# A change to a kernel

A Trainium2 kernel in Tile. Each change is traced through the code before it is run; then its result is given, and at the end why.

## The inputs

From the reference program:

~~~python
D_MODEL = 1024
BATCH = 1
SEQ = 256
DEPTH = 2
GRID_W = 64
BLOCK_Q = 128
EPS = 1e-6
N_BRANCH = 4
A_HEADS = 4
A_DH = 128
A_WIDTH = A_HEADS * A_DH
A_CHUNK = 128
A_CONV = 3
B_HEADS = 8
B_KV = 2
B_DH = 64
B_WIDTH = B_HEADS * B_DH
ROPE_THETA = 10000.0
C_HEADS = 8
C_DH = 64
C_WIDTH = C_HEADS * C_DH
C_WIN_R = 8
C_WIN_C = 16
D_HEADS = 4
D_DH = 64
D_DV = 2 * D_DH
D_WIDTH = D_HEADS * D_DV
D_FF = ((8 * D_MODEL + 3 * 256 - 1) // (3 * 256)) * 256
SPLIT_SIZES = (
    A_WIDTH, A_WIDTH, A_WIDTH, A_WIDTH, 4 * A_HEADS,
    B_WIDTH, B_KV * B_DH, B_KV * B_DH,
    C_WIDTH, C_WIDTH, C_WIDTH,
    2 * D_HEADS * D_DH, 2 * D_HEADS * D_DH, D_WIDTH,
    N_BRANCH * D_MODEL,
)
D_IN = sum(SPLIT_SIZES)
kernel_name = "hybrid_mlstm_gqa_natten_diffattn_encoder"
F32 = jnp.float32
_drawn_inputs = setup_inputs
def setup_inputs(seed: int = 0) -> dict:
    key = jax.random.key(seed)
    ks = jax.random.split(key, 26)
    L = DEPTH
    nrm = lambda k, shape, scale: jax.random.normal(k, shape, F32) * scale
    gain = lambda k, shape: 1.0 + 0.02 * jax.random.normal(k, shape, F32)
    fb = jnp.linspace(3.0, 6.0, A_HEADS, dtype=F32)
    zh = jnp.zeros((A_HEADS,), F32)
    gate_offset = jnp.concatenate([zh, fb, zh, fb])
    return {
        "x": jax.random.normal(ks[0], (BATCH, SEQ, D_MODEL), F32),
        "norm1_g": gain(ks[1], (L, D_MODEL)),
        "w_in": nrm(ks[2], (L, D_MODEL, D_IN), D_MODEL ** -0.5),
        "a_conv_w": nrm(ks[3], (L, A_CONV, 2 * A_WIDTH), A_CONV ** -0.5),
        "a_gate_bias": gate_offset[None] + nrm(ks[4], (L, 4 * A_HEADS), 0.1),
        "a_norm_g": gain(ks[5], (L, A_WIDTH)),
        "b_qnorm_g": gain(ks[6], (L, B_DH)),
        "b_knorm_g": gain(ks[7], (L, B_DH)),
        "c_rpb": nrm(ks[8], (L, C_HEADS, 2 * C_WIN_R - 1, 2 * C_WIN_C - 1), 0.02),
        "d_lambda_q1": nrm(ks[9], (L, D_DH), 0.1),
        "d_lambda_k1": nrm(ks[10], (L, D_DH), 0.1),
        "d_lambda_q2": nrm(ks[11], (L, D_DH), 0.1),
        "d_lambda_k2": nrm(ks[12], (L, D_DH), 0.1),
        "d_subln_g": gain(ks[13], (L, D_DV)),
        "w_up_a": nrm(ks[14], (L, A_WIDTH, D_MODEL), A_WIDTH ** -0.5),
        "w_up_b": nrm(ks[15], (L, B_WIDTH, D_MODEL), B_WIDTH ** -0.5),
        "w_up_c": nrm(ks[16], (L, C_WIDTH, D_MODEL), C_WIDTH ** -0.5),
        "w_up_d": nrm(ks[17], (L, D_WIDTH, D_MODEL), D_WIDTH ** -0.5),
        "w_out": nrm(ks[18], (L, D_MODEL, D_MODEL), D_MODEL ** -0.5),
        "norm2_g": gain(ks[19], (L, D_MODEL)),
        "w_ffn_gate": nrm(ks[20], (L, D_MODEL, D_FF), D_MODEL ** -0.5),
        "w_ffn_up": nrm(ks[21], (L, D_MODEL, D_FF), D_MODEL ** -0.5),
        "w_ffn_down": nrm(ks[22], (L, D_FF, D_MODEL), D_FF ** -0.5),
        "final_g": gain(ks[23], (D_MODEL,)),
    }
def setup_inputs(seed=0):
    import zlib
    import numpy as np
    out = dict(_drawn_inputs(seed))
    spreads = {}
    factors = {'a_norm_g': 6.042,
     'b_qnorm_g': 8.0,
     'b_knorm_g': 8.0,
     'c_rpb': 36.891,
     'd_lambda_q1': 4.439,
     'd_subln_g': 4.54,
     'norm2_g': 3.0,
     'final_g': 8.415}
    for name, (base, spread) in spreads.items():
        noise = np.random.default_rng([zlib.crc32(name.encode()), seed]).standard_normal(out[name].shape)
        drawn = base * np.exp(spread * noise) if base else spread * noise
        out[name] = jnp.asarray(drawn.astype(out[name].dtype))
    for name, factor in factors.items():
        out[name] = (out[name] * factor).astype(out[name].dtype)
    return out
~~~

## The kernel

This version passes the check below. Parts that the changes do not touch are left out, as marked.

~~~python
import math
from contextlib import ExitStack
import numpy as np
import concourse.bass as bass
import concourse.tile as tile
from concourse import mybir
from concourse.masks import make_identity
from concourse._compat import with_exitstack
F32 = mybir.dt.float32
F32R = mybir.dt.float32r
BF16 = mybir.dt.bfloat16
AF = mybir.ActivationFunctionType
ALU = mybir.AluOpType
AX = mybir.AxisListType
L = 2
S = 256
D = 1024
DFF = 2816
NFB = DFF // 256
EPS = 1e-6
NEG = -1e30
DEBUG = False
LIMIT = 3
O_AQ, O_AK, O_AV, O_AO, O_AG = 0, 512, 1024, 1536, 2048
O_BQ, O_BK, O_BV = 2064, 2576, 2704
O_CQ, O_CK, O_CV = 2832, 3344, 3856
O_DQ, O_DK, O_DV = 4368, 4880, 5392
O_GL = 5904
BRANCHES = ("a", "d", "b", "c")
GATE_SLOT = {"a": 0, "b": 1, "c": 2, "d": 3}
P_AGB, P_NG = 0, 16
P_QN, P_QS, P_KN, P_KS = 528, 592, 656, 720
P_L = 784
P_SUB = 1040
P_W = 1168
C_G1, C_G2, C_CONV = 0, 8, 16
C_W = 40
K_COS, K_SIN, K_TRI, K_CM = 0, 128, 256, 640
K_W = 704
def unit_order():
    o = []
    for n in ("aq", "ak", "av", "dq", "dk", "dv", "bq"):
        o += [("in", n, 0), ("in", n, 1)]
    o += [("bkv", 0, 0)]
    for n in ("cq", "ck", "cv", "ao"):
        o += [("in", n, 0), ("in", n, 1)]
    for b in BRANCHES:
        gates = [[("in", "g%s%d" % (b, c), 0), ("in", "g%s%d" % (b, c), 1)] for c in (0, 1)]
        ups = [[("up", b, c)] for c in (0, 1)]
        o += sum([gates[0], ups[0], gates[1], ups[1]] if b == BRANCHES[-1] else gates + ups, [])
    for kh in (0, 1):
        for c in (0, 1):
            o += [("wo", kh, c)]
    for j in range(NFB):
        o += [("gu", j, 0), ("gu", j, 1)]
        if 1 <= j < NFB - 1:
            o += [("dn", j - 1, 0)]
    o += [("dn", NFB - 2, 0), ("dn", NFB - 1, 0)]
    return o
NU = len(unit_order())
class Res:
    def __init__(self, tiles):
        self.free = list(tiles)
        self.pend = []
        self.n = len(tiles)
    def ok(self, n=1):
        return len(self.free) >= n
    def get(self):
        return self.free.pop(0)
    def put(self, *ts):
        self.pend += ts
    def flush(self):
        self.free += self.pend
        self.pend = []
@with_exitstack
def trunk(ctx: ExitStack, tc, x_in, wts, wag, par, parc, cst, dist, t2w, fg, out):
    nc = tc.nc
    V, A, G, T = nc.vector, nc.scalar, nc.gpsimd, nc.tensor
    order = unit_order()
    pool = ctx.enter_context(tc.tile_pool(name="sb", bufs=1))
    psp = ctx.enter_context(tc.tile_pool(name="ps", bufs=1, space=bass.MemoryType.PSUM))
    def sb(name, shape, dt=F32):
        return pool.tile(shape, dt, name=name, tag=name)
    dense = [psp.tile([128, 512], F32, name="pd%d" % i, tag="pd%d" % i) for i in range(3)]
    PS = Res([psp.tile([128, 512], F32, name="pa%d" % i, tag="pa%d" % i) for i in range(5)])
    W2 = Res([sb("w2_%d" % i, [128, 528]) for i in range(7)])
    K4 = Res([sb("k4_%d" % i, [128, 1024]) for i in range(6)])
    QK = Res([sb("qk_%d" % i, [128, 1024]) for i in range(4)])
    VV = Res([sb("vv_%d" % i, [128, 1032]) for i in range(3)])
    YT = Res([sb("yt_%d" % i, [128, 2, 4, S], F32R) for i in range(3)])
    T2 = Res([sb("t2_%d" % i, [128, 2, 384]) for i in range(2)])
    SM = Res([sb("sm_%d" % i, [128, 16]) for i in range(8)])
    everyres = [PS, W2, K4, QK, VV, YT, T2, SM]
    ident = sb("ident", [128, 128])
    make_identity(nc, ident)
    cs = sb("cs", [128, K_W])
    mA = sb("mA", [128, 384])
    alibi = sb("alibi", [128, 4, 384], BF16)
    mhalf = sb("mhalf", [128, 20])
    lnsc = sb("lnsc", [128, 1])
    x = sb("x", [128, 2, D])
    xT = sb("xT", [128, 2, 8, S], F32R)
    acc = sb("acc", [128, 2, D])
    pt = sb("pt", [128, P_W])
    pc2 = [sb("pc%d" % i, [128, C_W]) for i in range(L)]
    rope = sb("rope", [128, 4, 2, 64])
    rowz = sb("rowz", [128, 2, 2, 36])
    iz = sb("iz", [128, 2, 36])
    wagr = sb("wagr", [128, 128])
    wagh = sb("wagh", [128, 128], F32R)
    wagl = sb("wagl", [128, 128], F32R)
    NRAW, NHL = 3, 3
    raw = [sb("raw%d" % i, [128, 1024]) for i in range(NRAW)]
    whi = [sb("whi%d" % i, [128, 2048], F32R) for i in range(NHL)]
    wlo = [sb("wlo%d" % i, [128, 2048], F32R) for i in range(NHL)]
    with tc.manual_schedule():
        tasks = []
        pending = []
        state = {"load": 0, "split": 0.0, "bank": 0, "u": 0, "live": 0}
        total_units = L * NU
        def load_next():
            u = state["load"]
            if u < 2 * total_units:
                nc.sync.dma_start(raw[u % NRAW], wts[u // 2][:, (u % 2) * 1024:(u % 2 + 1) * 1024])
                state["load"] += 1
        def split_half():
            s = state["split"]
            u, h = int(s), int((s - int(s)) * 2)
            if u >= total_units or u >= state["live"] + NHL:
                return
            sl = slice(h * 1024, (h + 1) * 1024)
            r, hi, lo = raw[(2 * u + h) % NRAW], whi[u % NHL], wlo[u % NHL]
            A.activation(hi[:, sl], r, AF.Copy)
            V.tensor_tensor(lo[:, sl], r, hi[:, sl].bitcast(F32), op=ALU.subtract)
            state["split"] = s + 0.5
            load_next()
        def step_tasks(limit):
            n = 0
            for t in list(tasks):
                try:
                    idle = next(t)
                except StopIteration:
                    tasks.remove(t)
                    continue
                if not idle:
                    n += 1
                    if n >= limit:
                        break
            return n
        def flush():
            for r in everyres:
                r.flush()
        def slot(split=True, limit=LIMIT):
            flush()
            now = [p for p in pending if p[0] <= 0]
            rest = [(p[0] - 1, p[1]) for p in pending if p[0] > 0]
            pending[:] = rest
            for _, f in now:
                f()
            step_tasks(limit)
            if split:
                split_half()
        def later(f, d=1):
            pending.append((d, f))
        def until(cond):
            n = 0
            while not cond():
                slot(split=False, limit=8)
                n += 1
                assert n < 400, "stuck"
            if n and DEBUG:
                import traceback
                print("wait", n, "at unit", state["u"], order[(state["u"]) % NU], traceback.extract_stack()[-2].lineno)
        def bank():
            b = dense[state["bank"] % 3]
            state["bank"] += 1
            return b
        def unit(kind, a, b, keep=0):
            u = state["u"]
            state["live"] = u - keep
            assert order[u % NU] == (kind, a, b), (order[u % NU], kind, a, b)
            while state["split"] < u + 1:
                split_half()
            state["u"] = u + 1
            return whi[u % NHL], wlo[u % NHL]
        def mm3(ps, lh, ll, rh, rl, start, stop):
            T.matmul(ps, lh, rh, start=start, stop=False)
            T.matmul(ps, lh, rl, start=False, stop=False)
            T.matmul(ps, ll, rh, start=False, stop=stop)
        def tsl(t):
            return slice(t * 128, (t + 1) * 128)
        def x_ready(half):
            until(lambda: bnd["cnt"] >= 4 * bnd["i"] - 2 + 2 * half)
        def in512(name, evac):
            ps = (bank(), bank())
            for half in (0, 1):
                x_ready(half)
                hi, lo = unit("in", name, half)
                for t in (0, 1):
                    for k in range(4):
                        kt = half * 4 + k
                        w = slice(k * 512, (k + 1) * 512)
                        mm3(ps[t], xT[:, 0, kt, tsl(t)], xT[:, 1, kt, tsl(t)],
                            hi[:, w], lo[:, w], kt == 0, kt == 7)
                    if half == 1:
                        later(lambda t=t: evac(t, ps[t]))
                    slot()
        def split_psum(src, hi, lo):
            A.activation(hi, src, AF.Copy)
            V.tensor_tensor(lo, src, hi.bitcast(F32), op=ALU.subtract)
        def rsq(o, i, n):
            G.tensor_tensor(o, i, mhalf[:, :n], op=ALU.pow)
        xv = x_in.rearrange("(t p) d -> p t d", p=128)
        nc.scalar.dma_start(x[:, :, 0:512], xv[:, :, 0:512])
        load_next()
        nc.scalar.dma_start(pc2[0], parc[0])
        load_next()
        nc.scalar.dma_start(x[:, :, 512:1024], xv[:, :, 512:1024])
        for _ in range(NRAW - 2):
            load_next()
        nc.scalar.dma_start(pc2[1], parc[1])
        nc.gpsimd.dma_start(pt, par[0])
        nc.gpsimd.dma_start(wagr, wag[0])
        nc.gpsimd.dma_start(cs, cst)
        dtile = W2.get()
        nc.gpsimd.dma_start(dtile[:, :384], dist)
        V.memset(mhalf, -0.5)
        V.memset(lnsc, math.log(0.25 * 128 ** -0.5))
        G.memset(rowz, 0.0)
        G.memset(iz, 0.0)
        def tables():
            yield False
            yield False
            V.tensor_scalar(mA, cs[:, K_TRI:K_TRI + 384], -1.0, NEG, op0=ALU.add, op1=ALU.mult)
            yield False
            for h in range(4):
                V.tensor_scalar(alibi[:, h, :], dtile[:, :384], -(2.0 ** (-2.0 * (h + 1))), None, op0=ALU.mult)
            W2.put(dtile)
        stats = [sb("st%d" % i, [128, 12]) for i in range(2)]
        bnd = {"i": 0, "cnt": 0, "sq": 0}
        def boundary_chunk(t, c, gcol, st):
            while not (PS.ok(1) and W2.ok(1)):
                yield True
            p, w = PS.get(), W2.get()
            for k in range(4):
                T.transpose(p[:, k * 128:(k + 1) * 128], x[:, t, c * 512 + k * 128:c * 512 + (k + 1) * 128], ident)
            yield False
            w4 = w[:, :512].rearrange("p (k n) -> p k n", k=4)
            V.tensor_tensor(w4, p.rearrange("p (k n) -> p k n", k=4),
                            gcol[:, 4 * c:4 * c + 4].unsqueeze(2).to_broadcast([128, 4, 128]), op=ALU.mult)
            hi = xT[:, 0, 4 * c:4 * c + 4, tsl(t)]
            lo = xT[:, 1, 4 * c:4 * c + 4, tsl(t)]
            A.activation(hi, w4, AF.Copy)
            V.tensor_tensor(lo, w4, hi.bitcast(F32), op=ALU.subtract)
            PS.put(p)
            bnd["cnt"] += 1
            yield False
            A.activation(w[:, :512], x[:, t, c * 512:(c + 1) * 512], AF.Square,
                         accum_out=st[:, 2 * c + t:2 * c + t + 1])
            W2.put(w)
            bnd["sq"] += 1
            if bnd["sq"] % 4 == 0:
                stat_finish(st)
        def stat_finish(st):
            V.tensor_tensor(st[:, 4:6], st[:, 0:2], st[:, 2:4], op=ALU.add)
            V.tensor_scalar(st[:, 4:6], st[:, 4:6], 1.0 / D, EPS, op0=ALU.mult, op1=ALU.add)
            rsq(st[:, 6:8], st[:, 4:6], 2)
            V.tensor_scalar(st[:, 8:10], st[:, 6:8], 0.5, None, op0=ALU.mult)
            V.tensor_tensor(st[:, 10:12], st[:, 6:8], st[:, 8:10], op=ALU.mult)
        def next_stats():
            st = stats[bnd["i"] % 2]
            bnd["i"] += 1
            return st
        def transposer(src, dst, nt, evac):
            for j in range(0, nt, 2):
# ... lines 276 to 302 left out
        def conv_qk(tok, dst, base, pc):
            for hp in (0, 1):
                while not (PS.ok(1) and W2.ok(3)):
                    yield True
                p, xp, cv, th = PS.get(), W2.get(), W2.get(), W2.get()
# ... lines 308 to 316 left out
                for i in (0, 1):
                    w = C_CONV + 3 * (base + 2 * hp + i)
                    c = cv[:, i * 256:(i + 1) * 256]
                    V.tensor_scalar(c, p[:, i * 256:(i + 1) * 256], pc[:, w + 1:w + 2], None, op0=ALU.mult)
                    V.scalar_tensor_tensor(c, xv[:, i, 0:256], pc[:, w:w + 1], c, op0=ALU.mult, op1=ALU.add)
                    V.scalar_tensor_tensor(c, xv[:, i, 2:258], pc[:, w + 2:w + 3], c, op0=ALU.mult, op1=ALU.add)
# ... lines 323 to 328 left out
                yield False
        def a_gates(st, gps, res):
            while not W2.ok(3):
                yield True
# ... lines 333 to 344 left out
            for t in (0, 1):
                V.scalar_tensor_tensor(g[:, 16 * t:16 * t + 16], p[:, 16 * t:16 * t + 16], st[:, 6 + t:7 + t],
                                       pt[:, P_AGB:P_AGB + 16], op0=ALU.mult, op1=ALU.add)
            PS.put(p)
# ... lines 349 to 354 left out
            mn, ab = w1[:, 48:64], w1[:, 64:80]
            V.tensor_scalar(mn, f, 0.0, None, op0=ALU.min)
            A.activation(ab, f, AF.Abs)
            A.activation(ab, ab, AF.Exp, scale=-1.0)
            yield False
            z, q, pl = w1[:, 80:96], w1[:, 96:112], w1[:, 112:128]
            V.tensor_scalar(z, ab, 2.0, None, op0=ALU.add)
            V.reciprocal(z, z)
            V.tensor_tensor(z, z, ab, op=ALU.mult)
            V.tensor_tensor(q, z, z, op=ALU.mult)
            V.tensor_scalar(pl, q, 1.0 / 17.0, None, op0=ALU.mult)
            for n in (15, 13, 11, 9, 7, 5, 3):
                V.scalar_tensor_tensor(pl, pl, 1.0 / n, q, op0=ALU.add, op1=ALU.mult)
# ... lines 368 to 390 left out
            PS.put(p)
            V.tensor_scalar(w2[0:36, 128:384], ar, 0.0, None, op0=ALU.max)
            a_, b_ = w2, w0
            for i in range(8):
# ... lines 395 to 417 left out
            W2.put(w1)
        def a_main(l, st, B):
            q, k, g = B["q"], B["k"], B["g"]
            while not K4.ok(1):
# ... lines 422 to 509 left out
        def soft_item(B, i, kind, vcols):
# ... lines 511 to 521 left out
            for c in (0, 1):
# ... lines 523 to 527 left out
                else:
                    for qt in (0, 1):
                        off = (1 - qt) * 128
                        bias = B["t2"][i][:, c, off:off + 256] if kind == "c" else alibi[:, i, off:off + 256]
                        V.tensor_tensor_reduce(e[c][:, qt * 256:(qt + 1) * 256], ps[c][:, qt * 256:(qt + 1) * 256],
                                               bias, 1.0, -3e38, ALU.add, ALU.max,
                                               accum_out=mx[:, 2 * c + qt:2 * c + qt + 1])
                    V.tensor_scalar(nm[:, c2], mx[:, c2], -1.0, None, op0=ALU.mult)
                for qt in (0, 1):
                    n = 2 * c + qt
                    q2 = slice(qt * 256, (qt + 1) * 256)
                    A.activation(e[c][:, q2], (ps[c] if kind == "b" else e[c])[:, q2], AF.Exp,
                                 scale=sc[:, qt:qt + 1] if kind == "b" else 1.0,
                                 bias=nm[:, n:n + 1], accum_out=zz[:, n:n + 1])
                PS.put(ps[c])
                if kind != "d":
                    V.reciprocal(rz[:, c2], zz[:, c2])
# ... lines 545 to 547 left out
            if kind == "d":
                V.reciprocal(rz, zz)
                V.tensor_scalar(rz[:, 2:4], rz[:, 2:4], B["nlam"], None, op0=ALU.mult)
                for qt in (0, 1):
                    q2 = slice(qt * 256, (qt + 1) * 256)
                    V.tensor_scalar(e[0][:, q2], e[0][:, q2], rz[:, qt:qt + 1], None, op0=ALU.mult)
                    V.scalar_tensor_tensor(e[0][:, q2], e[1][:, q2], rz[:, 2 + qt:3 + qt], e[0][:, q2],
                                           op0=ALU.mult, op1=ALU.add)
                yield False
            nc_ = 1 if kind == "d" else 2
            while not PS.ok(nc_):
                yield True
            ps = [PS.get() for _ in range(nc_)]
            for c in range(nc_):
                for kt in (0, 1):
                    for qt in (0, 1):
                        T.transpose(ps[c][:, kt * 256 + qt * 128:kt * 256 + (qt + 1) * 128],
                                    e[c][:, qt * 256 + kt * 128:qt * 256 + (kt + 1) * 128], ident)
            yield False
            for c in range(nc_):
                if c == 0:
                    A.activation(e[c][:, 0:512], ps[c], AF.Copy)
                else:
                    V.tensor_copy(e[c][:, 0:512], ps[c])
            PS.put(*ps)
            yield False
            while not PS.ok(1):
# ... lines 575 to 583 left out
            for qt in (0, 1):
# ... lines 585 to 589 left out
                else:
                    A.activation(y[:, 0:64], p[:, qt * 128:qt * 128 + 64], AF.Identity, scale=rz[:, qt:qt + 1])
                    V.tensor_scalar(y[:, 64:128], p[:, 320 + qt * 128:384 + qt * 128], rz[:, 2 + qt:3 + qt], None,
                                    op0=ALU.mult)
            PS.put(p)
            W2.put(*e)
            SM.put(sm)
            B["done"] += 1
        def spawn_items(B, kind, vcols, gate=None):
            for i in range(4):
                if gate is not None:
                    yield from gate(i)
                tasks.append(soft_item(B, i, kind, vcols))
        def new_y(B):
            while not K4.ok(1):
                yield True
            B["yraw"] = K4.get()
            B["y"] = B["yraw"].rearrange("p (t n) -> p t n", t=2)
            B["done"] = 0
        def finish(B):
            yield from y_up(B["y"], lambda yt: B.__setitem__("yt", yt))
            K4.put(B["yraw"])
# ... lines 612 to 619 left out
                def ev(o, i, nm=nm):
                    if nm == "q":
                        A.activation(o, i, AF.Copy, scale=scale)
                    else:
                        V.tensor_copy(o, i)
# ... lines 625 to 627 left out
        def d_main(l, B):
            li = 0.8 - 0.6 * math.exp(-0.3 * l)
            while not SM.ok(2):
                yield True
# ... lines 632 to 641 left out
            V.tensor_tensor(sm[:, 2:3], sm[:, 1:2], sm[:, 0:1], op=ALU.subtract)
            V.tensor_scalar(sm[:, 2:3], sm[:, 2:3], -li, None, op0=ALU.add)
            B["nlam"] = sm[:, 2:3]
            B["ss"] = ss
# ... lines 646 to 669 left out
        def b_main(l, B, bsm):
# ... lines 671 to 690 left out
            for t in (0, 1):
                for (src, nh, ci, si) in ((q3[:, t], 8, 0, 1), (k3[:, t, 0:2], 2, 2, 3)):
# ... lines 693 to 702 left out
                    yield False
            V.tensor_scalar(b20, b20, 0.125, None, op0=ALU.mult)
            W2.put(wa, wb)
            B["sc"] = bsm
# ... lines 707 to 725 left out
            yield from qk_to_T(B, 0.125)
            yield from new_y(B)
            while "v" not in B:
                yield True
            def gate(i):
                while not T2.ok(1):
                    yield True
                t2 = T2.get()
                nc.sync.dma_start(t2, t2w[l, i])
                tv = t2.rearrange("p h (s n) -> p (h s) n", n=64)
                G.tensor_tensor(tv, tv, cs[:, K_CM:K_CM + 64].unsqueeze(1).to_broadcast([128, 12, 64]), op=ALU.add)
                B["t2"][i] = t2
                yield False
            v3 = B["v"][:, 0:1024].rearrange("p (t n) -> p t n", t=2)
            yield from spawn_items(B, "c", lambda kt, i: v3[:, kt, i * 128:(i + 1) * 128], gate)
            while B["done"] < 4:
                yield True
            QK.put(B["q"], B["k"])
            VV.put(B["v"])
            yield from finish(B)
        bsm = sb("bsm", [128, 2, 10])
        mvt = sb("mvt", [128, 16])
        st = next_stats()
        for t in (0, 1):
            tasks.append(boundary_chunk(t, 0, pc2[0][:, C_G1:C_G1 + 8], st))
        until(lambda: bnd["cnt"] == 2)
        for _ in range(2):
            split_half()
        for t in (0, 1):
            tasks.append(boundary_chunk(t, 1, pc2[0][:, C_G1:C_G1 + 8], st))
        tasks.append(tables())
        for l in range(L):
            Bs = {b: {} for b in BRANCHES}
            pc = pc2[l]
            rc = lambda t, st=st: st[:, 6 + t:7 + t]
            rh = lambda t, st=st: st[:, 8 + t:9 + t]
            def tok_evac(B, key, res, st=st):
                until(lambda: res.ok(1))
                tl = res.get()
                left = [2]
                def ev(t, p):
                    A.activation(tl[:, t * 512:(t + 1) * 512], p, AF.Identity, scale=rc(t))
                    left[0] -= 1
                    if left[0] == 0:
                        B[key] = tl
                return ev
            Ba = Bs["a"]
            Ba["mvt"] = mvt
            A.activation(wagh, wagr, AF.Copy)
            V.tensor_tensor(wagl, wagr, wagh.bitcast(F32), op=ALU.subtract)
            in512("aq", tok_evac(Ba, "qt", K4))
            until(lambda: PS.ok(1))
            gps = PS.get()
            for kt in range(8):
                w = slice(16 * kt, 16 * kt + 16)
                mm3(gps[0:16, 0:256], wagh[:, w], wagl[:, w], xT[:, 0, kt, :], xT[:, 1, kt, :], kt == 0, kt == 7)
            Ba["g"] = {}
            def a_flow(l=l, st=st, Ba=Ba, gps=gps):
                for nm, base in (("q", 0), ("k", 4)):
                    while (nm + "t") not in Ba:
# ... lines 786 to 792 left out
                while "v" not in Ba or "m" not in Ba["g"]:
                    yield True
                yield from a_main(l, st, Ba)
            tasks.append(a_gates(st, gps, Ba["g"]))
            tasks.append(a_flow())
            slot()
            in512("ak", tok_evac(Ba, "kt", K4))
            until(lambda: VV.ok(1))
            va = VV.get()
            va4 = va.rearrange("p (t h n) -> p t h n", t=2, h=4)
            G.memset(va.rearrange("p (g n) -> p g n", n=129)[:, :, 128:129], 1.0)
            cnt = [0]
            def ev_av(t, p):
                A.activation(va4[:, t, :, 0:128], p.rearrange("p (h n) -> p h n", h=4), AF.Identity, scale=rc(t))
                cnt[0] += 1
                if cnt[0] == 2:
                    Ba["v"] = va
            in512("av", ev_av)
            tasks.append(d_main(l, Bs["d"]))
            in512("dq", tok_evac(Bs["d"], "qt", K4))
            in512("dk", tok_evac(Bs["d"], "kt", K4))
            in512("dv", tok_evac(Bs["d"], "v", VV))
            Bb = Bs["b"]
            in512("bq", tok_evac(Bb, "qt", K4))
            tasks.append(b_main(l, Bb, bsm))
            until(lambda: VV.ok(1))
            vb = VV.get()
            hi, lo = unit("bkv", 0, 0)
            left = [2]
            def ev_bkv(t, p):
                A.activation(vb[:, t * 256:(t + 1) * 256], p[:, 0:256], AF.Identity, scale=rc(t))
                left[0] -= 1
                if left[0] == 0:
                    Bb["v"] = vb
            for t in (0, 1):
                p = bank()
                for kt in range(8):
                    w = slice(kt * 256, (kt + 1) * 256)
                    mm3(p[:, 0:256], xT[:, 0, kt, tsl(t)], xT[:, 1, kt, tsl(t)], hi[:, w], lo[:, w], kt == 0, kt == 7)
                later(lambda t=t, p=p: ev_bkv(t, p))
                slot()
            tasks.append(c_main(l, Bs["c"]))
            in512("cq", tok_evac(Bs["c"], "qt", K4))
            in512("ck", tok_evac(Bs["c"], "kt", K4))
            in512("cv", tok_evac(Bs["c"], "v", VV))
            until(lambda: K4.ok(1))
            go = K4.get()
            gl_ = [2]
            def ev_ao(t, p):
                o = go[:, t * 512:(t + 1) * 512]
                A.activation(o, p, AF.Tanh, scale=rh(t))
                V.scalar_tensor_tensor(o, o, 1.0, pt[:, P_NG:P_NG + 512], op0=ALU.add, op1=ALU.mult)
                gl_[0] -= 1
                if gl_[0] == 0:
                    Ba["go"] = go
            in512("ao", ev_ao)
            mTs = {}
            def mt_chunk(c):
                while not YT.ok(1):
                    yield True
                m = YT.get()
                for t in (0, 1):
                    while not PS.ok(1):
                        yield True
                    p = PS.get()
                    for k in range(4):
                        T.transpose(p[:, k * 128:(k + 1) * 128],
                                    acc[:, t, c * 512 + k * 128:c * 512 + (k + 1) * 128], ident)
                    yield False
                    p4 = p.rearrange("p (k n) -> p k n", k=4)
                    hi_, lo_ = m[:, 0, :, tsl(t)], m[:, 1, :, tsl(t)]
                    A.activation(hi_, p4, AF.Copy, scale=0.5)
                    V.scalar_tensor_tensor(lo_, p4, 0.5, hi_.bitcast(F32), op0=ALU.mult, op1=ALU.subtract)
                    PS.put(p)
                mTs[c] = m
            for bi, b in enumerate(BRANCHES):
                ths = {}
                def gates_(c, ths=ths, b=b):
                    until(lambda: K4.ok(1))
                    th = ths[c] = K4.get()
                    def ev_g(t, p):
                        A.activation(th[:, t * 512:(t + 1) * 512], p, AF.Tanh, scale=rh(t))
                    in512("g%s%d" % (b, c), ev_g)
                def ups_(c, ths=ths, b=b, bi=bi):
                    until(lambda: "yt" in Bs[b])
                    yt = Bs[b]["yt"]
                    th = ths[c]
                    hi, lo = unit("up", b, c)
                    def ev_u(t, p):
                        g = th[:, t * 512:(t + 1) * 512]
                        a = acc[:, t, c * 512:(c + 1) * 512]
                        if bi == 0:
                            V.scalar_tensor_tensor(a, g, 1.0, p, op0=ALU.add, op1=ALU.mult)
                        else:
                            V.scalar_tensor_tensor(g, g, 1.0, p, op0=ALU.add, op1=ALU.mult)
                            (G if bi < 3 else V).tensor_tensor(a, a, g, op=ALU.add)
                        if t == 1:
                            K4.put(th)
                            if bi == 3:
                                tasks.append(mt_chunk(c))
                    for t in (0, 1):
                        p = bank()
                        for k in range(4):
                            w = slice(k * 512, (k + 1) * 512)
                            mm3(p, yt[:, 0, k, tsl(t)], yt[:, 1, k, tsl(t)], hi[:, w], lo[:, w], k == 0, k == 3)
                        later(lambda t=t, p=p: ev_u(t, p))
                        slot()
                    if c == 1:
                        YT.put(yt)
                if bi == 3:
                    gates_(0), ups_(0), gates_(1), ups_(1)
                else:
                    gates_(0), gates_(1), ups_(0), ups_(1)
            st2 = next_stats()
            until(lambda: 0 in mTs and PS.ok(4))
            oacc = {(t, c): PS.get() for c in (0, 1) for t in (0, 1)}
            def resid(t, c, p, gcol, st_):
                V.tensor_tensor(x[:, t, c * 512:(c + 1) * 512], x[:, t, c * 512:(c + 1) * 512], p, op=ALU.add)
                PS.put(p)
                later(lambda: tasks.insert(0, boundary_chunk(t, c, gcol, st_) if gcol is not None
                                           else final_chunk(t, c, st_)), 0)
            for kh in (0, 1):
                until(lambda: kh in mTs)
                m = mTs[kh]
                for c in (0, 1):
                    hi, lo = unit("wo", kh, c)
                    for t in (0, 1):
                        for k in range(4):
                            w = slice(k * 512, (k + 1) * 512)
                            mm3(oacc[t, c], m[:, 0, k, tsl(t)], m[:, 1, k, tsl(t)], hi[:, w], lo[:, w],
                                kh == 0 and k == 0, kh == 1 and k == 3)
                        if kh == 1:
                            later(lambda t=t, c=c: resid(t, c, oacc[t, c], pc[:, C_G2:C_G2 + 8], st2), 0)
                        slot()
                YT.put(m)
            hTs = {}
            dacc = {}
            def ffn_chunk(j, ps):
                while not (W2.ok(2) and YT.ok(1)):
                    yield True
                th, h, hT = W2.get(), W2.get(), YT.get()
                for t in (0, 1):
                    a_ = th[:, t * 256:(t + 1) * 256]
                    b_ = h[:, t * 256:(t + 1) * 256]
                    A.activation(a_, ps[t][:, 0:256], AF.Tanh, scale=st2[:, 8 + t:9 + t])
                    V.scalar_tensor_tensor(a_, a_, 1.0, ps[t][:, 0:256], op0=ALU.add, op1=ALU.mult)
                    V.scalar_tensor_tensor(b_, ps[t][:, 256:512], st2[:, 10 + t:11 + t], a_, op0=ALU.mult, op1=ALU.mult)
                    yield False
                while not PS.ok(1):
                    yield True
                p = PS.get()
                for t in (0, 1):
                    for k in (0, 1):
                        T.transpose(p[:, k * 256 + t * 128:k * 256 + (t + 1) * 128],
                                    h[:, t * 256 + k * 128:t * 256 + (k + 1) * 128], ident)
                yield False
                split_psum(p.rearrange("p (k n) -> p k n", k=2), hT[:, 0, 0:2, :], hT[:, 1, 0:2, :])
                PS.put(p)
                W2.put(th, h)
                hTs[j] = hT
            def ffn_gu(j):
                ps = (bank(), bank())
                for half in (0, 1):
                    x_ready(half)
                    hi, lo = unit("gu", j, half)
                    for t in (0, 1):
                        for k in range(4):
                            kt = half * 4 + k
                            w = slice(k * 512, (k + 1) * 512)
                            mm3(ps[t], xT[:, 0, kt, tsl(t)], xT[:, 1, kt, tsl(t)], hi[:, w], lo[:, w],
                                kt == 0, kt == 7)
                        if half == 1 and t == 0:
                            later(lambda: tasks.insert(0, ffn_chunk(j, ps)))
                        slot()
            def dn_mm(j, t, cc, hi, lo):
                hr = hTs[j]
                for k in (0, 1):
                    hh, hl = hr[:, 0, k, tsl(t)], hr[:, 1, k, tsl(t)]
                    first, last = j == 0 and k == 0, j == NFB - 1 and k == 1
                    for c in cc:
                        w = slice(k * 1024 + c * 512, k * 1024 + (c + 1) * 512)
                        mm3(dacc[t, c], hh, hl, hi[:, w], lo[:, w], first, last)
            def ffn_dn(j):
                until(lambda: j in hTs)
                if not dacc:
                    until(lambda: PS.ok(4))
                    for c in (0, 1):
                        for t in (0, 1):
                            dacc[t, c] = PS.get()
                hi, lo = unit("dn", j, 0)
                for t in (0, 1):
                    dn_mm(j, t, (0, 1), hi, lo)
                    slot()
                YT.put(hTs[j])
            for j in range(NFB):
                ffn_gu(j)
                if 1 <= j < NFB - 1:
                    ffn_dn(j - 1)
            last = l == L - 1
            st = next_stats()
            if not last:
                nc.scalar.dma_start(pt, par[l + 1])
                nc.scalar.dma_start(wagr, wag[l + 1])
                gcol = pc2[l + 1][:, C_G1:C_G1 + 8]
            else:
                until(lambda: K4.ok(1))
                fgt = K4.get()
                nc.scalar.dma_start(fgt, fg.to_broadcast([128, D]))
                gcol = None
            def final_chunk(t, c, st_):
                xs = x[:, t, c * 512:(c + 1) * 512]
                while not W2.ok(1):
                    yield True
                w = W2.get()
                A.activation(w[:, :512], xs, AF.Square, accum_out=st_[:, 2 * c + t:2 * c + t + 1])
                W2.put(w)
                V.tensor_tensor(xs, xs, fgt[:, c * 512:(c + 1) * 512], op=ALU.mult)
                if c == 1:
                    V.tensor_tensor(st_[:, 4 + t:5 + t], st_[:, t:t + 1], st_[:, 2 + t:3 + t], op=ALU.add)
                    V.tensor_scalar(st_[:, 4 + t:5 + t], st_[:, 4 + t:5 + t], 1.0 / D, EPS, op0=ALU.mult, op1=ALU.add)
                    rsq(st_[:, 6 + t:7 + t], st_[:, 4 + t:5 + t], 1)
                    V.tensor_scalar(xs, xs, st_[:, 6 + t:7 + t], None, op0=ALU.mult)
                    nc.sync.dma_start(out[t * 128:(t + 1) * 128, 512:1024], xs)
                    x0 = x[:, t, 0:512]
                    A.activation(x0, x0, AF.Identity, scale=st_[:, 6 + t:7 + t])
                    nc.scalar.dma_start(out[t * 128:(t + 1) * 128, 0:512], x0)
                yield False
            j0, j1 = NFB - 2, NFB - 1
            until(lambda: j0 in hTs)
            w0 = unit("dn", j0, 0)
            w1 = unit("dn", j1, 0, 1)
            for c in (0, 1):
                for t in (0, 1):
                    dn_mm(j0, t, (c,), *w0)
                    until(lambda: j1 in hTs)
                    dn_mm(j1, t, (c,), *w1)
                    later(lambda t=t, c=c: resid(t, c, dacc[t, c], gcol, st), 0)
                    slot()
            YT.put(hTs[j0], hTs[j1])
            if last:
                until(lambda: not tasks and not pending)
def _layout(inp):
    f = {k: np.asarray(v) for k, v in inp.items()}
    dperm = np.concatenate([np.arange(0, 16), np.arange(32, 48), np.arange(16, 32), np.arange(48, 64)])
    swap = np.concatenate([dperm[32:], dperm[:32]])
    bh = (0, 4, 1, 5, 2, 6, 3, 7)
    bq = np.concatenate([O_BQ + 64 * h + dperm for h in bh])
    bk = np.concatenate([O_BK + 64 * h + dperm for h in range(2)])
    ydperm = np.concatenate([64 * h + np.arange(64) for h in bh])
    dcols = np.concatenate([np.concatenate([c * 256 + h * 64 + np.arange(64) for c in (0, 1)]) for h in range(4)])
    r512 = np.arange(512)
    cols = {"aq": O_AQ + r512, "ak": O_AK + r512, "av": O_AV + r512, "ao": O_AO + r512,
            "bq": bq, "cq": O_CQ + r512, "ck": O_CK + r512, "cv": O_CV + r512,
            "dq": O_DQ + dcols, "dk": O_DK + dcols, "dv": O_DV + r512}
    for b in BRANCHES:
        for c in (0, 1):
            cols["g%s%d" % (b, c)] = O_GL + GATE_SLOT[b] * D + c * 512 + r512
    bkv = np.concatenate([bk, O_BV + np.arange(128)])
    wts = np.empty((L * NU, 128, 2048), np.float32)
    u = 0
    for l in range(L):
        w_in = f["w_in"][l]
        ups = {b: f["w_up_" + b][l] for b in BRANCHES}
        ups["b"] = ups["b"][ydperm]
        for kind, a, b in unit_order():
            if kind == "in":
                m = w_in[b * 512:(b + 1) * 512][:, cols[a]].reshape(4, 128, 512)
            elif kind == "bkv":
                m = w_in[:, bkv].reshape(8, 128, 256)
            elif kind == "up":
                m = ups[a][:, b * 512:(b + 1) * 512].reshape(4, 128, 512)
            elif kind == "wo":
                m = f["w_out"][l][a * 512:(a + 1) * 512, b * 512:(b + 1) * 512].reshape(4, 128, 512)
            elif kind == "gu":
                r, c = slice(b * 512, (b + 1) * 512), slice(a * 256, (a + 1) * 256)
                m = np.concatenate([f["w_ffn_gate"][l][r, c], f["w_ffn_up"][l][r, c]], axis=1).reshape(4, 128, 512)
            else:
                m = f["w_ffn_down"][l][a * 256:(a + 1) * 256].reshape(2, 128, 1024)
            wts[u] = m.transpose(1, 0, 2).reshape(128, 2048)
            u += 1
    wag = np.stack([f["w_in"][l][:, O_AG:O_AG + 16].reshape(8, 128, 16).transpose(1, 0, 2).reshape(128, 128)
                    for l in range(L)])
    par = np.empty((L, 128, P_W), np.float32)
    parc = np.empty((L, 128, C_W), np.float32)
    for l in range(L):
        row = np.concatenate([
            f["a_gate_bias"][l], f["a_norm_g"][l],
            f["b_qnorm_g"][l][dperm], f["b_qnorm_g"][l][swap], f["b_knorm_g"][l][dperm], f["b_knorm_g"][l][swap],
            f["d_lambda_q1"][l], f["d_lambda_k1"][l], f["d_lambda_q2"][l], f["d_lambda_k2"][l],
            f["d_subln_g"][l]])
        par[l] = row
        parc[l, :, C_G1:C_G2] = f["norm1_g"][l].reshape(8, 128).T
        parc[l, :, C_G2:C_CONV] = f["norm2_g"][l].reshape(8, 128).T
        parc[l, :, C_CONV:] = f["a_conv_w"][l].reshape(3, 8, 128).transpose(2, 1, 0).reshape(128, 24)
    p = np.arange(128)
    ri = np.arange(6)[None, :] - 2 - (p // 64)[:, None] + 7
    ci = np.clip(np.arange(64)[None, :] - (p % 64)[:, None] + 15, 0, 30)
    t2w = f["c_rpb"][:, :, ri[:, :, None], ci[:, None, :]]
    t2w = t2w.reshape(L, 4, 2, 128, 384).transpose(0, 1, 3, 2, 4)
    return {"x": f["x"].reshape(S, D), "wts": wts, "wag": wag, "par": par, "parc": parc, "t2w": t2w,
            "fg": f["final_g"].reshape(1, D), **_consts()}
def _consts():
    p = np.arange(128)
    t = np.arange(S)
    inv = (np.float32(10000.0) ** (-np.arange(16, dtype=np.float32) / np.float32(16))).astype(np.float32)
    ang = np.concatenate([(t // 64).astype(np.float32)[:, None] * inv, (t % 64).astype(np.float32)[:, None] * inv], 1)
    c, s = np.cos(ang).astype(np.float32), np.sin(ang).astype(np.float32)
    cst = np.zeros((128, K_W), np.float32)
    cst[:, K_COS:K_COS + 128] = np.concatenate([c, c], 1).reshape(2, 128, 64).transpose(1, 0, 2).reshape(128, 128)
    cst[:, K_SIN:K_SIN + 128] = np.concatenate([-s, s], 1).reshape(2, 128, 64).transpose(1, 0, 2).reshape(128, 128)
    cst[:, K_TRI:K_TRI + 128] = p[:, None] <= p[None, :]
    cst[:, K_TRI + 128:K_TRI + 256] = 1.0
    cst[:, K_TRI + 256:K_TRI + 384] = p[:, None] >= p[None, :]
    col = p % 64
    w0 = np.clip(col - 8, 0, 48)
    kc = np.arange(64)
    cst[:, K_CM:K_CM + 64] = np.where((kc[None] >= w0[:, None]) & (kc[None] < w0[:, None] + 16), 0.0, NEG)
    dist = np.abs(p[:, None] + 128 - np.arange(384)[None, :]).astype(np.float32)
    return {"cst": cst, "dist": dist}
_INS = ["x", "wts", "wag", "par", "parc", "cst", "dist", "t2w", "fg"]
def kernel(**inputs):
# ... lines 1114 to 1116 left out
    data = _layout(inputs)
    nc = _bacc.Bacc("TRN2", target_bir_lowering=False, num_devices=1)
    arrays, args = {}, []
    for name in _INS:
        a = np.ascontiguousarray(data[name])
        arrays["in_%s_dram" % name] = a
        args.append(nc.dram_tensor("in_%s_dram" % name, a.shape, mybir.dt.from_np(a.dtype), kind="ExternalInput").ap())
    args.append(nc.dram_tensor("out_0_dram", (S, D), F32, kind="ExternalOutput").ap())
    with _tile.TileContext(nc) as tc:
        trunk(tc, *args)
    r = _run(nc, [arrays], core_ids=[0])
    return r.results[0]["out_0_dram"].reshape(1, S, D)
~~~

## The check

Each version is built for the chip and then run in the instruction-level simulator with its race detector on. The run must end, and the outputs must be finite and agree with the reference within bounds. A version can fail by a data race, a semaphore race, a deadlock, NaN or inf, wrong values, a read of memory that it has not written, or a refusal by the build. The simulator fills memory that was never written with NaN and refuses most reads of bytes that still belong to an earlier tile. Tile gives a tile its slot at its first write; tiles of one tag take their slots in the order in which the code first writes them, while other ready work may be reordered; a deadlock over slots is found when the kernel is built. The race detector takes semaphore waits and drains, with what follows from them, as order. Queue order serves between TensorE's matmuls and transposes, except in the row-tile case below; on another engine it does not order a compute instruction's write after an earlier compute instruction's read, whatever the distance. It also counts as data races, when nothing orders them, two engines on one PSUM bank and 32-partition quadrant, reads included; two matmuls from different row tiles of one tiling mode into one bank and quadrant; and two Pool instructions in which different Q7 cores both read or both write the same 16 partitions, the cores being counted from each operand's start partition. A wait on an engine's compute instruction covers its earlier compute instructions. Most reads of SBUF or PSUM bytes last written under another tensor's name are refused, padding included.

## Change 1, to the kernel above

~~~diff
--- before.py
+++ after.py
@@ -20,7 +20,7 @@
 EPS = 1e-6
 NEG = -1e30
 DEBUG = False
-LIMIT = 3
+LIMIT, SLOT, FILL, SPLIT_FIRST = 4, 2.6, 0.8, True
 O_AQ, O_AK, O_AV, O_AO, O_AG = 0, 512, 1024, 1536, 2048
 O_BQ, O_BK, O_BV = 2064, 2576, 2704
 O_CQ, O_CK, O_CV = 2832, 3344, 3856
@@ -72,10 +72,26 @@
     def flush(self):
         self.free += self.pend
         self.pend = []
+class Meter:
+    def __init__(self, eng, fixed, per):
+        self.eng, self.fixed, self.per, self.used, self.lag = eng, fixed, per, 0.0, 0.0
+    def __getattr__(self, name):
+        f = getattr(self.eng, name)
+        def call(out, *a, **k):
+            self.used += self.fixed + self.per * math.prod(out.shape[1:])
+            return f(out, *a, **k)
+        return call
+    def turn(self, span):
+        self.lag = max(0.0, self.lag + self.used - span)
+        self.used = 0.0
+    @property
+    def load(self):
+        return self.lag + self.used
 @with_exitstack
 def trunk(ctx: ExitStack, tc, x_in, wts, wag, par, parc, cst, dist, t2w, fg, out):
     nc = tc.nc
-    V, A, G, T = nc.vector, nc.scalar, nc.gpsimd, nc.tensor
+    G, T = nc.gpsimd, nc.tensor
+    V, A = Meter(nc.vector, 0.08, 1.05e-3), Meter(nc.scalar, 0.2, 0.85e-3)
     order = unit_order()
     pool = ctx.enter_context(tc.tile_pool(name="sb", bufs=1))
     psp = ctx.enter_context(tc.tile_pool(name="ps", bufs=1, space=bass.MemoryType.PSUM))
@@ -134,9 +150,11 @@
             V.tensor_tensor(lo[:, sl], r, hi[:, sl].bitcast(F32), op=ALU.subtract)
             state["split"] = s + 0.5
             load_next()
-        def step_tasks(limit):
+        def step_tasks(limit, span):
             n = 0
             for t in list(tasks):
+                if span and max(V.load, A.load) > span * FILL:
+                    break
                 try:
                     idle = next(t)
                 except StopIteration:
@@ -150,22 +168,26 @@
         def flush():
             for r in everyres:
                 r.flush()
-        def slot(split=True, limit=LIMIT):
+        def slot(split=True, limit=LIMIT, span=SLOT):
             flush()
+            V.turn(span)
+            A.turn(span)
             now = [p for p in pending if p[0] <= 0]
             rest = [(p[0] - 1, p[1]) for p in pending if p[0] > 0]
             pending[:] = rest
             for _, f in now:
                 f()
-            step_tasks(limit)
-            if split:
+            if split and SPLIT_FIRST:
+                split_half()
+            step_tasks(limit, span)
+            if split and not SPLIT_FIRST:
                 split_half()
         def later(f, d=1):
             pending.append((d, f))
         def until(cond):
             n = 0
             while not cond():
-                slot(split=False, limit=8)
+                slot(split=False, limit=8, span=0)
                 n += 1
                 assert n < 400, "stuck"
             if n and DEBUG:
~~~

### Trace

1. The diff, in order.
 - `LIMIT, SLOT, FILL, SPLIT_FIRST = 4, 2.6, 0.8, True`: up to four task steps per slot, plus a time budget.
 - `class Meter`: wraps an engine, adds `fixed + per * prod(out.shape[1:])` to `used` and forwards the call. `turn(span)` carries the excess into `lag`; `load` is `lag + used`.
 - `V, A = Meter(...)`: every V and A call is metered. G, T and `nc.*` DMAs are not. No buffer, bank, tag or index changes.
 - `step_tasks(limit, span)`: breaks before any task if `span` is nonzero and `max(V.load, A.load) > span * FILL`, that is 2.08.
 - `slot(...)`: turns both meters, runs the pending functions, splits, then steps tasks (previously tasks, then split).
 - `until`: calls `slot` with `span=0`, so nothing breaks there, and `turn(0)` only accumulates lag.

2. Does the wrapper itself hold? `call(out, *a, **k)` needs the output as first positional argument. The printed calls do that: `V.memset(mhalf, -0.5)`, `V.reciprocal(z, z)`, `A.activation(hi[:, sl], r, AF.Copy)`. `__getattr__` fires only for missing names, so `used`, `lag`, `turn` and `load` resolve normally. The left-out lines cannot be checked for this. The instructions, operands and engines are the same; only the order of emission changes.

3. Can moving the split ahead of the tasks overwrite a weight buffer? `split_half` returns if `u >= state["live"] + NHL`. With live = 0 it may fill units 0, 1 and 2, which are slots 0, 1 and 2 of `whi`. Unit 3 waits for live = 1, set when unit 1 is requested, after all matmuls of unit 0 have been written. Raw buffers: three loads are made first, and each split is followed by load n into `raw[n % 3]`, the buffer just read. That guard closes this one.

4. Which reads depend on a task having advanced? Matmul reads of `xT` are gated by `x_ready`: `bnd["cnt"] >= 4 * bnd["i"] - 2 + 2 * half`. `up` is gated by `"yt" in Bs[b]`, `wo` by `kh in mTs`, `dn` by `j in hTs`. The evacuation in `tok_evac` reads `scale=rc(t)`, which is `st[:, 6 + t:7 + t]`. Those columns are written only by `stat_finish`, through `rsq(st[:, 6:8], st[:, 4:6], 2)`, called when `bnd["sq"] % 4 == 0`. `sq` is raised in the third step of `boundary_chunk`, after `cnt` has been raised in its second. So `x_ready` does not cover `st[:, 6:8]`. Can the budget hold the third steps back past the evacuation?

5. Costs. One `split_half`: V 0.08 + 1024 × 0.00105 = 1.155, A 0.2 + 0.870 = 1.070. Second step of `boundary_chunk`: V 2 × (0.08 + 0.538) = 1.235, A 0.635. Its Square: A 0.635.

6. The start, layer 0. The memsets leave V.used about 0.18. Tasks are chunks (0,0) and (1,0). `until(cnt == 2)`: its first slot writes both groups of transposes; its second runs both second steps, giving cnt = 2, V +2.47, A +1.27. Both third steps remain. Two direct `split_half` calls add V 2.31, A 2.14, and split = 1.0. Chunks (0,1), (1,1) and `tables` are appended. The `wagh`/`wagl` pair adds A 0.31, V 0.21.

7. `in512("aq")`, half 0. `x_ready(0)` needs cnt >= 2 and passes with no slot. `tok_evac`'s `until(res.ok(1))` also passes at once, with six K4 tiles free.
 - Slot after t = 0: V.lag = 0.18 + 4.99 − 2.6 = 2.58. The split raises load to 3.73, above 2.08: break, no task steps.
 - Slot after t = 1: V.lag = 1.13. The split raises it to 2.29, above 2.08: break again. split = 2.0.

8. Half 1. `x_ready(1)` needs cnt >= 4.
 - First `until` slot, span 0: chunks (0,0) and (1,0) do their Squares, sq = 2, and end; chunks (0,1) and (1,1) write transposes; `tables` takes its first yield.
 - Second `until` slot: chunks (0,1) and (1,1) take their second steps, cnt = 4, V.used = 2.47; `tables` takes its second yield.
 The loop leaves. Two third steps are still unexecuted, sq = 2, and `stat_finish` has not run. V.lag is 2.29, V.used 2.47.

9. `unit("in", "aq", 1)` needs split >= 2, which holds, so it emits nothing.
 - After t = 0: `later(evac 0)` with d = 1, then `slot()`. V.lag = 2.29 + 2.47 − 2.6 = 2.16. The pending entry has d = 1, so it only drops to 0. The split makes V.load 3.31, above 2.08: `step_tasks` breaks before the first task. sq stays 2.
 - After t = 1: `later(evac 1)`, then `slot()`. V.lag = 0.71. Entry 0 now has d = 0 and runs before any task: `A.activation(tl[:, 0:512], p, AF.Identity, scale=rc(0))` reads `st[:, 6:7]`.
 No write of that column has been emitted. Only columns 0 and 1 of `st0` were written, by the first two Squares.

10. Would an engine wait or the dependency tracking repair it? The read comes first in program order, so the later pow into `st[:, 6:8]` is ordered after it as a write after a read. The step_tasks call of this same slot follows the evacuation (V.load 0.71 + 1.155 = 1.87, under 2.08), so `stat_finish` can be emitted there, one slot too late. In the earlier version the slot after t = 0 always stepped three tasks, which finished both chunks and ran `stat_finish` before evac 0. The break removes that implicit guarantee. The Trainium skill's ScalarE page states that scale is applied as `func(scale * in + bias)`, with per-partition pointer operands, so the unwritten value enters every element of the tile `tl`.

11. Sensitivity: in the decisive slot V.load is 3.31 against 2.08. Dropping the 0.18 of memsets still leaves more than 3.1. The outcome does not hang on rounding, nor on the left-out parts of `transposer`, `a_gates` or `soft_item`, since none of those tasks exists yet.

12. Remaining places. Could less task stepping deadlock the builder loop? `until` uses span 0, so tasks always advance there, and nothing printed shows a cycle. Dense-bank evacuation delay is unchanged, since pending functions are not metered out. Later boundaries share the same ungated gap: `st2` in the FFN and `st` in layer 1 are read through `cnt` gates only. They come after the failure and are not traced further.

13. Weighing: the read of `st0[:, 6:7]` before any write is certain, because the order of emission is computed in Python. It is the first fault met, in the first evacuation of layer 0. The bytes hold the NaN fill, so the symptom could be reported as NaN in the `aq` tile; the cause is a read of never-written memory. Forecast: the run fails with an uninitialised read, G ahead of E.

Verdict before the run: it reads memory that it has not written, or goes out of bounds (chance of passing: 4 in 100).

### Result

The version read memory that it had not written, or went out of bounds.

~~~text
RuntimeError: Attempt to read data for sbuf tensor st0_150 (id: 66) accessed memory that's uninitialized
~~~

## Trying a fix

Steps 4 to 10 found it: `st0` is the tile whose column 6 the first `aq` evacuation reads before `stat_finish`. A repair can gate on `sq`; `x_ready` covers every reader. The budget also unguards `ffn_chunk`'s bank reads and the order of chunks inserted at the front.

~~~diff
--- before.py
+++ after.py
@@ -213,5 +213,5 @@
             return slice(t * 128, (t + 1) * 128)
         def x_ready(half):
-            until(lambda: bnd["cnt"] >= 4 * bnd["i"] - 2 + 2 * half)
+            until(lambda: bnd["cnt"] >= 4 * bnd["i"] - 2 + 2 * half and (half == 0 or bnd["sq"] >= 4 * bnd["i"]))
         def in512(name, evac):
             ps = (bank(), bank())
@@ -932,5 +932,5 @@
                 V.tensor_tensor(x[:, t, c * 512:(c + 1) * 512], x[:, t, c * 512:(c + 1) * 512], p, op=ALU.add)
                 PS.put(p)
-                later(lambda: tasks.insert(0, boundary_chunk(t, c, gcol, st_) if gcol is not None
+                later(lambda: tasks.append(boundary_chunk(t, c, gcol, st_) if gcol is not None
                                            else final_chunk(t, c, st_)), 0)
             for kh in (0, 1):
@@ -950,4 +950,5 @@
             hTs = {}
             dacc = {}
+            drained = [0]
             def ffn_chunk(j, ps):
                 while not (W2.ok(2) and YT.ok(1)):
@@ -960,4 +961,5 @@
                     V.scalar_tensor_tensor(a_, a_, 1.0, ps[t][:, 0:256], op0=ALU.add, op1=ALU.mult)
                     V.scalar_tensor_tensor(b_, ps[t][:, 256:512], st2[:, 10 + t:11 + t], a_, op0=ALU.mult, op1=ALU.mult)
+                    drained[0] += 1
                     yield False
                 while not PS.ok(1):
@@ -974,4 +976,5 @@
                 hTs[j] = hT
             def ffn_gu(j):
+                until(lambda: drained[0] >= 2 * j)
                 ps = (bank(), bank())
                 for half in (0, 1):
~~~

Half 1 now waits for all four Squares, so `stat_finish` precedes every evacuation. `drained` keeps a dense bank from reuse before `ffn_chunk` has read it, and appending keeps column half 0 ahead of half 1. Each wait steps tasks without the budget, and their W2 and YT tiles come free. The remaining risk is a cycle over K4 tiles between the slower tasks and the main flow, which left-out lines hide. Chance of passing: 77 in 100.

The patched version passed the check.

The pass confirms that gating half 1 on `sq` cures the fault; it was not run on a chip. No run tested the append or `drained` hunks alone, so neither is proven needed. The latter waits for both reads of chunk j−1, though `ffn_gu(j)` reuses only its first bank, and these waits step tasks outside the budget. "`x_ready` covers every reader" is false: `final_chunk` reads column `6 + t` behind its own `rsq`. Raising `cnt` after the Square is another place.

## Why change 1 failed

The deciding rule, write before read, comes from the message and the code's order: where a budget can hold back the step of a task that writes a value, and the value is read outside those tasks, its gate must count that step. The starting kernel had no budget, so the slot after t = 0 ran both last steps and `stat_finish`. A chip would be harmed: ScalarE would scale the whole half tile by stale bytes, and nothing orders the later write first.

The trace in hindsight. Step 9 decided it, with the loads of steps 6 to 8, which recount to within rounding.

Step 2 goes too far in "The instructions, operands and engines are the same": `Res.get` hands out the first free tile, so another order of task steps can give a task another tile or bank.

Step 4 is false in "written only by `stat_finish`": `final_chunk` also writes `st_[:, 6 + t:7 + t]`, at the end of the last layer, too late to matter.

Step 10 is false in "`stat_finish` can be emitted there": it counts V.load (1.87) alone. A.load is 0.635 + 1.070 = 1.71, and chunk (0,1)'s Square takes it to 2.34, above 2.08, so chunk (1,1) is not stepped and `sq` stops at 3. It is also false in "every element of the tile `tl`": evac 0 writes `tl[:, 0:512]` alone, and the other half takes column 7.

Step 12 is false in "Dense-bank evacuation delay is unchanged": the dense pair of `ffn_gu` is read by `ffn_chunk`, a task, which the budget can hold back. Whether that, or the gap at `st2` and the next `st`, would have failed is unsettled by the runs; the patched version gates all of them.

To carry over. When a scheduler in the builder gains a budget that can skip tasks, check for each value read outside those tasks whether its gate counts the step that writes that value or only an earlier step.
